# A change to a kernel

A Trainium2 kernel in raw Bass. Each change is traced through the code before it is run; then its result is given, and at the end why.

## The inputs

From the reference program:

~~~python
D_MODEL = 1024
BATCH = 1
SEQ = 256
DEPTH = 2
GRID_W = 64
CTX_LEN = 256
D_FF = 2816
MIX_W = D_MODEL
A_W = MIX_W // 2
B_W = MIX_W - A_W
GMLP_GROUPS = 4
GMLP_CH = A_W // GMLP_GROUPS
GMLP_CHUNK = 128
HGRN_HEADS = 4
HGRN_K = B_W // HGRN_HEADS
HGRN_V = B_W // HGRN_HEADS
HGRN_CHUNK = 64
IN_W = 2 * A_W + 5 * B_W
N_MOD = 9
EPS = 1e-6
POS_THETA = 10000.0
_first_inputs = first_inputs
_narrow_inputs = first_inputs
DEPTH_2 = 1
N_MEM = 256
HEAD_DIM = 64
DIL_PATTERNS = ((128, 1), (512, 4), (2048, 16))
N_GROUPS = len(DIL_PATTERNS)
ATTN_SLOTS = 4
ATTN_HEADS = N_GROUPS * ATTN_SLOTS
ATTN_WIDTH = ATTN_HEADS * HEAD_DIM
ATTN_OUT = ATTN_SLOTS * HEAD_DIM
ROT_DIM = HEAD_DIM // 4
ROPE_THETA = 500000.0
CONV_WIDTH = 768
CONV_K = 3
MEM_HEADS = 4
MEM_HEAD_DIM = 128
MEM_WIDTH = MEM_HEADS * MEM_HEAD_DIM
N_BRANCH = 3
IN_SIZES = (ATTN_WIDTH, ATTN_WIDTH, ATTN_WIDTH, CONV_WIDTH, CONV_WIDTH, CONV_WIDTH,
            MEM_WIDTH, N_BRANCH * D_MODEL)
TOP_K = 2
def setup_inputs(seed=0):
    out = dict(first_inputs(seed))
    for name, value in second_inputs(seed + 1).items():
        if name != "x":
            out[name + "_2"] = value
    return out
def setup_inputs(seed=0):
    import zlib
    import numpy as np
    out = dict(_drawn_inputs(seed))
    spreads = {}
    factors = {'g_mix_2': 3.105,
     'g_mem_2': 8.0,
     'g_qn_attn_2': 8.0,
     'g_kn_attn_2': 8.0,
     'g_qn_mem_2': 8.0,
     'g_kn_mem_2': 8.0,
     'g_ffn_2': 2.985,
     'b_router_group_2': 17.182,
     'b_router_expert_2': 24.445}
    for name, (base, spread) in spreads.items():
        noise = np.random.default_rng([zlib.crc32(name.encode()), seed]).standard_normal(out[name].shape)
        drawn = base * np.exp(spread * noise) if base else spread * noise
        out[name] = __import__('jax').numpy.asarray(drawn.astype(out[name].dtype))
    for name, factor in factors.items():
        out[name] = (out[name] * factor).astype(out[name].dtype)
    return out
~~~

## The kernel

This version passes the check below. Parts that the changes do not touch are left out, as marked.

~~~python
from contextlib import ExitStack, contextmanager
import numpy as np
import concourse.bass as bass
from concourse import mybir
F32 = mybir.dt.float32
I32 = mybir.dt.int32
ALU = mybir.AluOpType
ACT = mybir.ActivationFunctionType
AX = mybir.AxisListType.X
P = 128
D = 1024
KD = D // P
L = 256
T2 = 2 * L
FF = 2816
KF = FF // P
DEPTH = 2
# ... lines 18 to 27 stand in the diff
EXP_FF = 512
# ... lines 29 to 31 left out
WORK = 24064
# ... lines 33 to 37 left out
ROUND = 12582912.0
# ... lines 39 to 45 stand in the diff
for _name, _w in (("b_ada", DEPTH * N_MOD * KD), ("g_norm", DEPTH * 3 * KD), ("g_gmlp", DEPTH * 4), ("lb", 2 * DEPTH * 4),
                  ("g_hgrn", DEPTH * 4), ("g_final", KD), ("g_mix", KD), ("g_mem", KD), ("g_qa", 1), ("g_ka", 1),
# ... lines 48 to 60 left out
        if sem not in self.seen:
            self.seen[sem] = Tally()
        return self.seen[sem]
    def count(self, sem, k=1):
        self.tally(sem).n += k
    def next(self, sem, k=1):
# ... lines 67 to 70 left out
        before = {}
# ... lines 72 to 77 left out
        for sem, k in steps.items():
# ... lines 79 to 97 left out
    return stage[0] in ("ada", "gate", "up", "down", "z", "wo", "mem", "in2", "proj", "out2")
# ... lines 99 to 102 left out
    for stage in main:
# ... lines 104 to 219 left out
        for n, stage in enumerate(plan):
# ... lines 221 to 308 left out
def build(nc, a, out):
    with ExitStack() as ctx:
        def sb(name, shape, dt=F32):
# ... lines 312 to 341 stand in the diff
        off = [0]
        def shaped(v, *shape):
            names = "abcd"[:len(shape)]
            return v if len(shape) == 1 else v.rearrange(
                f"p ({' '.join(names)}) -> p {' '.join(names)}", **dict(zip(names, shape)))
        def part(*shape):
            n = int(np.prod(shape))
# ... lines 349 to 354 stand in the diff
        blk64 = wsbs[:, 6 * L:6 * L + P]
        rot = wsbs[:, 6 * L + P:6 * L + 2 * P]
        zero = wsbs[:, 6 * L + 2 * P:6 * L + 3 * P]
# ... lines 358 to 364 stand in the diff
        ckt = shaped(pmt[:, 10 * P:14 * P], 2, 2, P)
        kt = shaped(pmt[:, 14 * P:16 * P], 2, P)
# ... lines 367 to 373 left out
        og = part(4, L)
        uv_at = off[0]
        uu = part(4, L)
        vg = part(2, 512)
        uv = shaped(work[:, uv_at:uv_at + KD * L], KD, L)
        ex_at = off[0]
        ex = part(2, LEVELS + 2, L)
        sq4 = shaped(work[:, ex_at:ex_at + 4 * L], 4, L)
        r4 = shaped(work[:, ex_at + 4 * L:ex_at + 8 * L], 4, L)
# ... lines 383 to 394 left out
        qm = part(4, L)
# ... lines 396 to 402 stand in the diff
        rwt = part(2, 32)
# ... lines 404 to 423 left out
        ext = shaped(work[:, ext_at:WORK], MOE_SLOTS - SLOTS, SLAB)
        ht = shaped(pmt[:], 2, D)
        su = shaped(pmt[:, 0:4 * L], 2, 2, L)
        tt2 = shaped(pmt[:, 4 * L:8 * L], 2, 2, L)
        wq = shaped(glamask[:], N_QUAD, L)
# ... lines 429 to 435 stand in the diff
        fb_slab = sem("fb_slab")
# ... lines 437 to 446 left out
        x2_done = sem("x2_done")
# ... lines 448 to 464 left out
        fxh = sem("fxh")
        h_done = sem("h_done")
        cond_in = sem("cond_in")
        ctx_in = sem("ctx_in")
        const_in = sem("const_in")
# ... lines 470 to 480 left out
        gm_out = sem("gm_out")
# ... lines 482 to 493 left out
        o_out = sem("o_out")
        osq = sem("osq")
# ... lines 496 to 498 left out
        bo_done = sem("bo_done")
# ... lines 500 to 503 left out
        out_in = sem("out_in")
        xh_done = sem("xh_done")
# ... lines 506 to 520 left out
        wq_mm = sem("wq_mm")
# ... lines 522 to 527 stand in the diff
        wbe_mm = sem("wbe_mm")
# ... lines 529 to 547 left out
        yt_a = sem("yt_a")
        yt_d = sem("yt_d")
        spread = sem("spread")
        fin = sem("fin")
        N_CONST = 10
        def v(name, i0=0, n=1):
            c = VEC[name][0] + i0
# ... lines 555 to 561 stand in the diff
                    yield "gate_up", q, e
                if q + 1 < N_QUAD:
# ... lines 564 to 570 left out
# ... lines 571 to 577 stand in the diff
# ... lines 578 to 587 left out
        def _(sp):
            def first():
                for n, stage in enumerate(plan):
# ... lines 591 to 616 left out
                    else:
                        l, s, j = stage[1:]
                        src = a["w_out"][l * 4 + j]
# ... lines 620 to 626 stand in the diff
                    sp.wait_ge(ev_d, at.proj_at)
                elif j < MOE_SLOTS:
                    sp.wait_ge(fb_slab, at.slabs)
# ... lines 630 to 657 stand in the diff
            for t in range(2):
                last = nc.tensor.transpose(ps[0:N_EXP, 1, t * P:t * P + P], rwt[:, t, :], ident[:])
# ... lines 660 to 665 left out
            for q in range(N_QUAD):
# ... lines 667 to 669 left out
                last = nc.tensor.matmul(ps[:, 2 + (q // 2) % 2, (q % 2) * L:(q % 2) * L + L], sel[:, q, :],
                                        rwT[0:N_EXP, :], start=True, stop=True, skip_group_check=True)
                if q % 2:
# ... lines 673 to 680 stand in the diff
                for kind, q, e in moe_order():
                    if kind == "gate_up":
# ... lines 683 to 689 left out
                        for half in range(2):
                            if g:
                                pe.wait_ge(moe_gu, 2 * (g - 1) + half + 1)
                            for which in range(2):
                                w = moe_ready(j)
                                for c in range(2):
# ... lines 696 to 702 stand in the diff
# ... lines 703 to 715 left out
            def few_tokens():
# ... lines 717 to 745 left out
                def turn_hidden(g):
                    pe.wait_ge(hid_done, g + 1)
                    for c in range(QUAD):
                        last = nc.tensor.transpose(ps[:, g % 2, 256 + c * CAP:256 + c * CAP + CAP],
                                                   hid4[0:CAP, g % 2, c, :], ident[0:CAP, 0:CAP])
                    last.then_inc(tr_mm, 1)
# ... lines 752 to 771 stand in the diff
# ... lines 772 to 774 left out
                for kind, q, e in moe_order():
                    g = q * QUAD + (e or 0)
                    if kind == "gate_up":
# ... lines 778 to 782 left out
# ... lines 783 to 796 stand in the diff
# ... lines 797 to 800 left out
        def _(pe):
            S = Side(pe)
            def first():
# ... lines 804 to 806 left out
                for n, stage in enumerate(plan):
# ... lines 808 to 813 left out
# ... lines 814 to 820 stand in the diff
# ... lines 821 to 834 left out
                    elif kind == "turn":
                        vector = stage[1] * N_MOD + stage[2]
                        pe.wait_ge(ev_a, at.ada_at[stage[1:]])
                        for c in range(2):
                            last = nc.tensor.matmul(ps[:, 4 + vector % 2, L + 8 * c:L + 8 * c + 8],
                                                    adab[:, vector % 2, c * P:c * P + P], v("turn", 0, 8),
# ... lines 841 to 864 stand in the diff
# ... lines 865 to 876 left out
                    elif kind == "wo":
                        l, s, j = stage[1:]
                        pe.wait_ge(gm_out, PASS[l, s] + 1)
                        pe.wait_ge(bo_done, PASS[l, s] + 1)
                        b, w = fresh(), weights()
# ... lines 882 to 888 stand in the diff
# ... lines 889 to 1019 left out
                    elif kind == "xsum":
                        b = fresh()
                        pe.wait_ge(fadd, at.add_at[n])
# ... lines 1023 to 1029 stand in the diff
                        b, w = fresh(), weights()
                        for c in range(2):
                            for k in range(KD):
# ... lines 1033 to 1045 stand in the diff
                        if kind == "out2":
                            src, kn = mg, KD
# ... lines 1048 to 1108 left out
                    elif kind == "mix":
# ... lines 1110 to 1115 left out
                        for j in range(nb):
                            if form == "a":
                                g, tile = divmod(j, 2)
                                hd = g * 4 + slot
                                r0 = 64 * (slot % 2)
                                last = nc.tensor.matmul(ps[r0:r0 + 64, 7, L:L + P], va[:, tile, hd * 64:hd * 64 + 64],
# ... lines 1122 to 1128 stand in the diff
            experts(pe, S)
        @block.scalar
        def _(act):
# ... lines 1132 to 1136 left out
            def first():
                for n, stage in enumerate(plan):
# ... lines 1139 to 1141 left out
                        return at.group[n] % 4
# ... lines 1143 to 1150 stand in the diff
                        act.dma_start(rb[:, 36:44], a["desc"].partition_broadcast(P)).then_inc(const_in, 16)
# ... lines 1152 to 1158 stand in the diff
                        own(nc.scalar.activation(lb1[:, 1], lb1[:, 0], ACT.Abs))
                        own(nc.scalar.activation(lb1[:, 1], lb1[:, 1], ACT.Exp, scale=-1.0))
# ... lines 1161 to 1177 left out
                    elif kind == "z":
# ... lines 1179 to 1189 left out
                        nc.scalar.activation(dst, ps[:, b, :].rearrange("p (c n) -> p c n", c=2), func).then_inc(ev_a, 1)
                    elif kind == "square":
# ... lines 1192 to 1194 left out
                        elif s:
# ... lines 1196 to 1202 stand in the diff
                        r = at.norm_at[n]
                        cols = stream(s)
                        act.wait_ge(finv, r)
                        nc.scalar.activation(rs[:, cols], rs[:, cols], ACT.Sqrt).then_inc(frs, 1)
# ... lines 1207 to 1213 stand in the diff
                        gt1 = ex[:, d, 0:4, :]
                        if d == 0 and (l, s) == (1, 1):
                            act.wait_ge(pv_done, 48)
                        elif d == 0 and PASS[l, s]:
                            act.wait_ge(bo_done, PASS[l, s])
# ... lines 1219 to 1246 left out
                    elif kind == "msquare":
                        act.wait_ge(mem_in, 16)
                        nc.scalar.activation(hid[:, KD:2 * KD, :], hid[:, 0:KD, :], ACT.Square).then_inc(msq, 1)
                    elif kind == "mnorm":
                        act.wait_ge(minv, 1)
                        nc.scalar.activation(rs[:, L:T2], rs[:, L:T2], ACT.Sqrt).then_inc(mrs, 1)
                    elif kind == "mem":
# ... lines 1254 to 1262 stand in the diff
                        p = PASS[l, s]
# ... lines 1264 to 1277 left out
                    elif kind == "head":
                        l, s, hh = stage[1:]
                        if l:
                            act.wait_ge(pv_done, 32 + 4 * hh + 4)
# ... lines 1282 to 1300 stand in the diff
                        nc.scalar.activation(rs[:], rs[:], ACT.Sqrt).then_inc(xrs, 1)
                    elif kind == "norm2":
                        r = at.norm_at[n]
                        act.wait_ge(finv, r)
                        nc.scalar.activation(rs[:, 0:L], rs[:, 0:L], ACT.Sqrt).then_inc(frs, 1)
# ... lines 1306 to 1343 left out
                    elif kind == "mix":
# ... lines 1345 to 1351 left out
                        else:
# ... lines 1353 to 1359 stand in the diff
# ... lines 1360 to 1403 left out
                def outputs(q, j):
                    act.wait_ge(slab_done, moe_0 + j + QUAD)
                    nc.scalar.activation(yt[:, 0:D // 2], ps[:, 2, :], ACT.Copy).then_inc(yt_a, 1)
# ... lines 1407 to 1427 left out
        def _(dve):
# ... lines 1429 to 1433 left out
            def tt(o, i0, i1, op):
                return nc.vector.tensor_tensor(o, i0, i1, op)
            def ts(o, i0, s1, s2, op0, op1=ALU.bypass):
                return nc.vector.tensor_scalar(o, i0, s1, s2, op0, op1)
            def stt(o, i0, s, i1, op0, op1):
                return nc.vector.scalar_tensor_tensor(o, i0, s, i1, op0, op1)
            def first():
# ... lines 1441 to 1455 left out
                for n, stage in enumerate(plan):
# ... lines 1457 to 1469 left out
                    elif kind == "rope":
# ... lines 1471 to 1474 left out
                        for dst, quarter in ((sinn, 0.0), (cosn, 0.25)):
# ... lines 1476 to 1479 left out
                            own(stt(dst[:], rnd, -PI_2, dst[:], mul, add))
# ... lines 1481 to 1487 stand in the diff
                        nc.vector.memset(zero, 0.0).then_inc(zeroed, 1)
# ... lines 1489 to 1513 left out
                    elif kind == "down" and stage[5] == len(DOWN_K) - 1:
                        b = done()
# ... lines 1516 to 1531 stand in the diff
                        sq = squares_of(s, where)
# ... lines 1533 to 1535 left out
                        tt(sq[:, 2 * p:2 * p + 2, :], sq[:, 2 * p:2 * p + 2, :], sq[:, 2 * p - 2:2 * p, :], add).then_inc(fadd, 1)
                    elif kind == "norm":
# ... lines 1538 to 1541 left out
                        ts(rs[:, cols], ps[:, at.group[n] % 4, 0:L], 1.0 / D, EPS, mul, add).then_inc(ev_d, 1)
                        dve.wait_ge(ev_d, at.freed[at.group[n]][1])
# ... lines 1544 to 1550 stand in the diff
                        dve.wait_ge(gate_a, S.next(gate_a))
# ... lines 1552 to 1583 left out
                    elif kind == "gmlp":
# ... lines 1585 to 1592 left out
                        if l:
# ... lines 1594 to 1605 stand in the diff
# ... lines 1606 to 1697 left out
# ... lines 1698 to 1704 stand in the diff
                        dve.wait_ge(osum, p + 1)
                        own(ts(r4, psf[:, 2048:3072].rearrange("p (c n) -> p c n", c=4), 1.0 / P, EPS, mul, add))
                        nc.vector.reciprocal(r4, r4).then_inc(oinv, 1)
# ... lines 1708 to 1720 stand in the diff
                        tt(sq[:, 2 * p:2 * p + 2, :], sq[:, 2 * p:2 * p + 2, :], sq[:, 2 * p - 2:2 * p, :], add).then_inc(gadd, 1)
                    elif kind == "xnorm":
# ... lines 1723 to 1727 left out
                        stt(rs[:, L:T2], ps[:, b, L:T2], 1.0 / D, rs[:, 0:L], mul, mul).then_inc(ev_d, 1)
                        dve.wait_ge(ev_d, at.freed[at.group[n]][1])
                        own(ts(rs[:, L:T2], rs[:, L:T2], EPS, None, add))
                        nc.vector.reciprocal(rs[:, L:T2], rs[:, L:T2]).then_inc(xinv, 1)
# ... lines 1732 to 1741 stand in the diff
                        dve.wait_ge(fsum, r)
                        ts(rs[:, 0:L], ps[:, at.group[n] % 4, 0:L], 1.0 / D, EPS, mul, add).then_inc(ev_d, 1)
                        dve.wait_ge(ev_d, at.freed[at.group[n]][1])
# ... lines 1745 to 1751 stand in the diff
# ... lines 1752 to 1819 left out
# ... lines 1820 to 1826 stand in the diff
# ... lines 1827 to 1877 left out
                                      ).then_inc(wq_d, 1)
# ... lines 1879 to 1884 stand in the diff
# ... lines 1885 to 1891 left out
                for kind, q, e in moe_order():
# ... lines 1893 to 1899 left out
                    for half in range(2):
# ... lines 1901 to 1904 left out
                        dve.wait_ge(slab_done, moe_0 + j + 2 * half + 2)
                        tt(gu[:, g % 5, 2 * half:2 * half + 2, :], tt2[:, half, :, :],
                           ps[:, 2 * half + 1, :].rearrange("p (c n) -> p c n", c=2), ALU.mult).then_inc(moe_gu, 1)
                    if g + 2 < N_EXP:
# ... lines 1909 to 1914 stand in the diff
# ... lines 1915 to 1918 left out
# ... lines 1919 to 1925 stand in the diff
# ... lines 1926 to 1940 left out
                def outputs(j):
                    dve.wait_ge(slab_done, moe_0 + j + 2 * QUAD)
                    nc.vector.tensor_copy(yt[:, D // 2:D], ps[:, 3, :]).then_inc(yt_d, 1)
# ... lines 1944 to 1946 left out
                for kind, q, e in moe_order():
# ... lines 1948 to 1957 left out
# ... lines 1958 to 1966 stand in the diff
                all_tokens()
# ... lines 1968 to 1975 stand in the diff
# ... lines 1976 to 1992 left out
def slabs_of(w, cols=256):
# ... lines 1994 to 2000 left out
    cols = np.tile(np.arange(64), L // 64).astype(f)
# ... lines 2002 to 2006 left out
    pos = np.concatenate(emb, axis=-1).astype(f)
# ... lines 2008 to 2042 left out
    for name, src in (("xin", A["x"][0]), ("ctx", A["ctx"][0]), ("memx", A["mem_2"][0])):
# ... lines 2044 to 2049 left out
    cols = {
        "b_ada": chans_of(A["b_ada"]),
        "g_norm": cat([chans_of(A[n][l]) for l in range(DEPTH) for n in ("norm_ffn1_g", "norm_mix_g", "norm_ffn2_g")], 1),
        "g_gmlp": chans_of(A["gmlp_norm_g"]),
        "lb": cat([chans_of(A["hgrn_lb_fwd"]), chans_of(A["hgrn_lb_bwd"])], 1),
        "g_hgrn": chans_of(A["hgrn_norm_g"]), "g_final": chans_of(A["norm_final_g"]),
# ... lines 2056 to 2105 left out
~~~

## The check

Each version is built for the chip and then run in the instruction-level simulator with its race detector on. The run must end, and the outputs must be finite and agree with the reference within bounds. A version can fail by a data race, a semaphore race, a deadlock, NaN or inf, wrong values, a read of memory that it has not written, or a refusal by the build. The simulator fills memory that was never written with NaN and refuses most reads of bytes that still belong to an earlier tile.

## Change 1, to the kernel above

~~~diff
--- before.py
+++ after.py
@@ -18,10 +18,11 @@
 N_MOD = 9
 HEADS = 4
 EPS = 1e-6
-SLOTS = 4
+SLOTS = 8
 SLAB = KD * 256
 DOWN_K = (8, 7, 7)
 RING = 5
+AHEAD = 3
 PASS = {(0, 1): 0, (0, 0): 1, (1, 0): 2}
 LEVELS = 7
 N_EXP = 32
@@ -39,7 +40,7 @@
 CAP = 32
 QUAD = P // CAP
 N_QUAD = N_EXP // QUAD
-MOE_SLOTS = 12
+MOE_SLOTS = 16
 MOE_SLABS = 6 * N_EXP
 VEC = {}
 _n = 0
@@ -312,30 +313,26 @@
             return ctx.enter_context(nc.sbuf_tensor(name, shape, dt))
         def sem(name):
             return ctx.enter_context(nc.semaphore(name))
-        x = sb("x", [P, KD, T2])
-        h = sb("h", [P, KD, T2])
-        ring = sb("ring", [P, RING, SLAB])
+        x = sb("x", [P, KD, L])
+        h = sb("h", [P, KD, L])
+        ring = sb("ring", [P, AHEAD + RING, SLAB])
         rs = sb("rs", [P, T2])
         vec = sb("vec", [P, N_VEC])
         ident = sb("ident", [P, P])
         ones = sb("ones", [P, P])
-        cvec = sb("cvec", [P, KD, 32])
         mod = sb("mod", [P, DEPTH, N_MOD * KD, 2])
         gmod = sb("gmod", [P, DEPTH, 3, KD, 2])
         glamask = sb("glamask", [P, 2 * 8 * P])
         pmt = sb("pmt", [P, 2 * 8 * P])
         st = sb("st", [P, 4, P])
-        keep = sb("keep", [P, L])
         wsbs = sb("wsbs", [P, DEPTH * 8 * P])
-        sreg = sb("sreg", [P, 8 * P])
         be = sb("be", [P, 2, 8, 2])
         eb = sb("eb", [P, 2, 8, 2])
         lb1 = sb("lb1", [P, 4, 2, 4])
         vms = sb("vms", [P, 16])
         gfm = sb("gfm", [P, KD])
         rb = sb("rb", [P, 36 + 8])
-        cosn = sb("cosn", [P, L])
-        sinn = sb("sinn", [P, L])
+        rw = sb("rw", [P, KD, 36])
         work = sb("work", [P, WORK])
         ps = ctx.enter_context(nc.psum_tensor("ps", [P, 8, 512], F32))
         psf = ps[:].rearrange("p b n -> p (b n)")
@@ -349,6 +346,13 @@
             off[0] += n
             assert off[0] <= WORK, off[0]
             return shaped(work[:, off[0] - n:off[0]], *shape)
+        xs = (x, shaped(ring[:, 1, :], KD, L))
+        hs = (h, shaped(ring[:, 2, :], KD, L))
+        sreg = ring[:, 0, 0:8 * P]
+        cosn = ring[:, 0, 8 * P:8 * P + L]
+        sinn = ring[:, 0, 8 * P + L:8 * P + 2 * L]
+        cvec = shaped(ring[:, 0, 8 * P + 2 * L:8 * P + 3 * L], KD, 32)
+        keep = ring[:, 0, 8 * P + 3 * L:8 * P + 4 * L]
         ws = shaped(wsbs[:, 0:DEPTH * 4 * P], DEPTH, 4, P)
         bs = shaped(wsbs[:, DEPTH * 4 * P:], DEPTH, 4, P)
         amask = shaped(wsbs[:, 0:6 * L], 2, 3 * L)
@@ -358,7 +362,6 @@
         states = shaped(sreg[:], 8, P)
         opart = shaped(sreg[:], 4, L)
         posi = sreg[:, 0:L].bitcast(I32)
-        rw = shaped(sreg[:, 0:KD * 36], KD, 36)
         pm = shaped(pmt[:, 0:8 * P], 8, P)
         pms = shaped(pmt[:, 8 * P:10 * P], 2, P)
         adab = shaped(pmt[:, 10 * P:14 * P], 2, L)
@@ -396,7 +399,7 @@
         va = part(2, 768)
         cx = part(3, 6, L)
         gt = part(24, L)
-        km = x[:, 0:4, L:T2]
+        km = xs[1][:, 0:4, :]
         off[0] = 0
         lg = part(2, 36)
         ra = part(12, 2, 8)
@@ -429,7 +432,7 @@
         sel_flat = wsbs[0:N_EXP, 0:N_QUAD * P]
         sel = sel_flat.rearrange("p (q n) -> p q n", n=P)
         wbe = shaped(wsbs[:, N_QUAD * P:N_QUAD * P + 2 * L], 2, L)
-        selw = shaped(keep[0:N_EXP, 0:2 * P], 2, P)
+        selw = shaped(wsbs[0:N_EXP, N_QUAD * P + 2 * L:N_QUAD * P + 2 * L + 2 * P], 2, P)
         sc = shaped(pmt[:, 0:2 * 3 * L], 2, 3 * L)
         pt = shaped(glamask[:, 0:2 * 3 * L], 2, 3 * L)
         w_full = [sem(f"w_full{i}") for i in range(RING)]
@@ -522,6 +525,7 @@
         wq_a = sem("wq_a")
         wq_d = sem("wq_d")
         moe_full = [sem(f"moe_full{i}") for i in range(MOE_SLOTS // QUAD)]
+        moe_last = [sem(f"moe_last{i}") for i in range(4)]
         moe_s = sem("moe_s")
         moe_gu = sem("moe_gu")
         selw_done = sem("selw_done")
@@ -555,7 +559,7 @@
             return vec[:, c:c + n]
         def moe_slot(j):
             k = j % MOE_SLOTS
-            return ext[:, k, :] if k < 2 * QUAD else ring[:, k - 2 * QUAD, :]
+            return ext[:, k, :] if k < 2 * QUAD else ring[:, k - 2 * QUAD + QUAD if k < 3 * QUAD else k - 3 * QUAD, :]
         def moe_order():
             for q in range(N_QUAD):
                 for e in range(0 if q == 0 else 1, QUAD):
@@ -571,7 +575,7 @@
         def stream(s):
             return slice(s * L, s * L + L)
         def squares_of(s, where):
-            return uv if where == "uv" else h[:, :, stream(s)]
+            return uv if where == "uv" else hs[s][:, :, :]
         def order_of(d):
             return (1, 0) if d else (0, 1)
         def early_late(view, d):
@@ -620,7 +624,7 @@
                     k = at.slab[n]
                     if k >= RING:
                         sp.wait_ge(fb_slab, k - RING + 1)
-                    sp.dma_start(ring[:, k % RING, 0:width], src).then_inc(w_full[k % RING], 16)
+                    sp.dma_start(ring[:, AHEAD + k % RING, 0:width], src).then_inc(w_full[k % RING], 16)
             first()
             for j in range(0, MOE_SLABS, QUAD):
                 if j < 2 * QUAD:
@@ -630,28 +634,35 @@
                 else:
                     sp.wait_ge(slab_done, j - MOE_SLOTS + QUAD)
                 g = j // QUAD
-                dst = ext[:, QUAD * (g % 3):QUAD * (g % 3) + QUAD, :] if g % 3 < 2 else ring[:, 0:QUAD, :]
-                sp.dma_start(dst, a["w_moe"][g]).then_inc(moe_full[g % 3], 16)
-            sp.wait_ge(fin, 1)
-            n = 1
-            sp.dma_start(out, x[:, :, 0:L]).then_inc(out_in, 16)
-            sp.wait_ge(out_in, 16 * n)
+                k = g % 4
+                dst = ext[:, QUAD * k:QUAD * k + QUAD, :] if k < 2 else ring[:, QUAD * (3 - k):QUAD * (3 - k) + QUAD, :]
+                if j + QUAD < MOE_SLABS:
+                    sp.dma_start(dst, a["w_moe"][g]).then_inc(moe_full[k], 16)
+                    continue
+                for i in range(4):
+                    cols = slice(i * 2 * L, i * 2 * L + 2 * L)
+                    sp.dma_start(dst[:, :, cols], a["w_moe"][g][:, :, cols]).then_inc(moe_last[i], 16)
+            for half in range(2):
+                blk = slice(half * KD // 2, half * KD // 2 + KD // 2)
+                sp.wait_ge(fin, half + 1)
+                sp.dma_start(out[:, blk, :], xs[0][:, blk, :]).then_inc(out_in, 16)
+            sp.wait_ge(out_in, 32)
         def experts(pe, S):
             for t in range(2):
                 for k in range(KD):
                     if t == 0:
                         pe.wait_ge(xh_done, k + 1)
-                    last = nc.tensor.matmul(ps[:, t, 0:36], h[:, k, t * P:t * P + P], rw[:, k, :],
+                    last = nc.tensor.matmul(ps[:, t, 0:36], hs[0][:, k, t * P:t * P + P], rw[:, k, :],
                                             start=(k == 0), stop=(k == KD - 1))
             last.then_inc(rt_p, 1)
             pe.wait_ge(zeroed, 1)
             for b in range(4):
-                nc.tensor.matmul(ps[:, 4 + b, :], zero, x[:, 0, :], start=True, stop=False, skip_group_check=True)
+                nc.tensor.matmul(ps[:, 4 + b, :], zero, xs[0][:, 0:2, :], start=True, stop=False, skip_group_check=True)
             for t in range(2):
                 if t:
                     pe.wait_ge(ht_out, S.next(ht_out))
                 for k in range(KD):
-                    last = nc.tensor.transpose(psf[:, D + k * P:D + k * P + P], h[:, k, t * P:t * P + P], ident[:])
+                    last = nc.tensor.transpose(psf[:, D + k * P:D + k * P + P], hs[0][:, k, t * P:t * P + P], ident[:])
                 last.then_inc(ht_tp, 1)
             pe.wait_ge(ht_out, S.next(ht_out))
             pe.wait_ge(rt_used, S.next(rt_used))
@@ -673,8 +684,12 @@
                     last.then_inc(wq_mm, 1)
             pe.wait_ge(wq_a, S.next(wq_a))
             pe.wait_ge(wq_d, S.next(wq_d))
-            def moe_ready(j):
-                pe.wait_ge(moe_full[j // QUAD % 3], 16 * (j // MOE_SLOTS + 1))
+            def moe_ready(j, part=3):
+                if j + QUAD < MOE_SLABS:
+                    pe.wait_ge(moe_full[j // QUAD % 4], 16 * (j // MOE_SLOTS + 1))
+                else:
+                    for i in range(part + 1):
+                        pe.wait_ge(moe_last[i], 16)
                 return moe_slot(j)
             def all_tokens():
                 j = 0
@@ -696,7 +711,7 @@
                                     for k in range(KD):
                                         last = nc.tensor.matmul(ps[:, 2 * half + which, c * L:c * L + L],
                                                                 w[:, k * 256 + c * P:k * 256 + c * P + P],
-                                                                h[:, k, 0:L], start=(k == 0), stop=(k == KD - 1),
+                                                                hs[0][:, k, :], start=(k == 0), stop=(k == KD - 1),
                                                                 skip_group_check=True)
                                 last.then_inc(slab_done, 1)
                                 j += 1
@@ -752,20 +767,19 @@
                 def down(q, j):
                     pe.wait_ge(hv_out, QUAD * (q + 1))
                     for half in range(2):
-                        w = [moe_ready(j + half * QUAD + e) for e in range(QUAD)]
+                        if half and q + 1 == N_QUAD:
+                            spread_half(q, 0)
                         for k in range(4):
+                            w = [moe_ready(j + half * QUAD + e, k) for e in range(QUAD)]
                             for e in range(QUAD):
                                 last = nc.tensor.matmul(ps[e * CAP:e * CAP + CAP, 2 + half, :], hv[:, q % 2, e, k, :],
                                                         w[e][:, k * 512:k * 512 + 512],
                                                         start=(k == 0), stop=(k == 3), skip_group_check=True)
                         last.then_inc(slab_done, QUAD)
-                def spread_quad(q):
+                def spread_half(q, half):
                     pe.wait_ge(pick_wd, q + 1)
-                    for c in range(KD):
-                        if c == 0:
-                            pe.wait_ge(yt_a, q + 1)
-                        elif c == 4:
-                            pe.wait_ge(yt_d, q + 1)
+                    pe.wait_ge(yt_d if half else yt_a, q + 1)
+                    for c in range(4 * half, 4 * half + 4):
                         last = nc.tensor.matmul(ps[:, 4 + c // 2, (c % 2) * L:(c % 2) * L + L], yt[:, c * P:c * P + P],
                                                 pick_w[:, q % 2, :], start=False, stop=False, skip_group_check=True)
                     last.then_inc(spread, 1)
@@ -783,14 +797,15 @@
                         if g:
                             turn_hidden(g - 1)
                         if e == 1 and q:
-                            spread_quad(q - 1)
+                            spread_half(q - 1, 0)
+                            spread_half(q - 1, 1)
                         j += QUAD
                     else:
                         if q + 1 == N_QUAD:
                             turn_hidden(N_EXP - 1)
                         down(q, j)
                         j += 2 * QUAD
-                spread_quad(N_QUAD - 1)
+                spread_half(N_QUAD - 1, 1)
             pe.wait_ge(rt_max, S.next(rt_max))
             most = pe.value_load(count[0:1, 0:1], min_val=0, max_val=L)
             with pe.If(most > CAP):
@@ -814,7 +829,7 @@
                     def weights():
                         k = at.slab[n]
                         pe.wait_ge(w_full[k % RING], 16 * (k // RING + 1))
-                        return ring[:, k % RING, :]
+                        return ring[:, AHEAD + k % RING, :]
                     def h_ready(k):
                         if 8 * at.h_norms[n] > h_seen:
                             pe.wait_ge(h_done, 8 * (at.h_norms[n] - 1) + k + 1)
@@ -841,24 +856,23 @@
                                                     start=True, stop=True, skip_group_check=True)
                         last.then_inc(turned, 1)
                     elif kind in ("gate", "up") or (kind == "z" and stage[3] not in (4, 5, 6, 7)):
-                        cols = stream(stage[2])
+                        cols = stage[2]
                         b, w = fresh(), weights()
                         for c in range(2):
                             for k in range(KD):
                                 if c == 0:
                                     h_ready(k)
                                 last = nc.tensor.matmul(ps[:, b, c * L:c * L + L], w[:, k * L + c * P:k * L + c * P + P],
-                                                        h[:, k, cols], start=(k == 0), stop=(k == KD - 1))
+                                                        hs[cols][:, k, :], start=(k == 0), stop=(k == KD - 1))
                         last.then_inc(fb_slab, 1)
                         h_seen = max(h_seen, 8 * at.h_norms[n])
                     elif kind == "z":
-                        c0 = L * stage[2]
                         b, w = fresh(), weights()
                         for t in range(2):
                             for k in range(KD):
                                 if t == 0:
                                     h_ready(k)
-                                last = nc.tensor.matmul(ps[:, b, t * L:t * L + L], h[:, k, c0 + t * P:c0 + t * P + P],
+                                last = nc.tensor.matmul(ps[:, b, t * L:t * L + L], hs[stage[2]][:, k, t * P:t * P + P],
                                                         w[:, k * L:k * L + L], start=(k == 0), stop=(k == KD - 1))
                         last.then_inc(fb_slab, 1)
                         h_seen = max(h_seen, 8 * at.h_norms[n])
@@ -882,7 +896,7 @@
                         for c in range(2):
                             for k in range(KD):
                                 last = nc.tensor.matmul(ps[:, b, c * L:c * L + L], w[:, k * L + c * P:k * L + c * P + P],
-                                                        h[:, k, stream(s)], start=(k == 0), stop=(k == KD - 1))
+                                                        hs[s][:, k, :], start=(k == 0), stop=(k == KD - 1))
                         last.then_inc(fb_slab, 1)
                     elif kind == "sum":
                         s, where = stage[1:]
@@ -1023,7 +1037,7 @@
                         pe.wait_ge(gadd, 3)
                         for e in range(2):
                             for k in (6, 7):
-                                last = nc.tensor.matmul(ps[:, b, e * L:e * L + L], ones[:], h[:, k, stream(e)],
+                                last = nc.tensor.matmul(ps[:, b, e * L:e * L + L], ones[:], hs[e][:, k, :],
                                                         start=(k == 6), stop=(k == 7))
                         last.then_inc(xsum, 1)
                     elif kind == "in2" and stage[1] != "va":
@@ -1033,13 +1047,13 @@
                                 if c == 0 and stage[1:] == ("qk", 0):
                                     pe.wait_ge(x2_done, k + 1)
                                 last = nc.tensor.matmul(ps[:, b, c * L:c * L + L], w[:, k * L + c * P:k * L + c * P + P],
-                                                        h[:, k, 0:L], start=(k == 0), stop=(k == KD - 1))
+                                                        hs[0][:, k, :], start=(k == 0), stop=(k == KD - 1))
                         last.then_inc(fb_slab, 1)
                     elif kind == "in2":
                         b, w = fresh(), weights()
                         for t in range(2):
                             for k in range(KD):
-                                last = nc.tensor.matmul(ps[:, b, t * L:t * L + L], h[:, k, t * P:t * P + P],
+                                last = nc.tensor.matmul(ps[:, b, t * L:t * L + L], hs[0][:, k, t * P:t * P + P],
                                                         w[:, k * L:k * L + L], start=(k == 0), stop=(k == KD - 1))
                         last.then_inc(fb_slab, 1)
                     elif kind in ("proj", "out2"):
@@ -1122,7 +1136,7 @@
                                                         pt[:, u % 2, j * P:j * P + P], start=(j == 0), stop=(j == nb - 1))
                             else:
                                 last = nc.tensor.matmul(ps[:, 7, L:L + P],
-                                                        x[:, 4 + 2 * j + slot // 2, L + (slot % 2) * P:L + (slot % 2) * P + P],
+                                                        xs[1][:, 4 + 2 * j + slot // 2, (slot % 2) * P:(slot % 2) * P + P],
                                                         pt[:, u % 2, j * P:j * P + P], start=(j == 0), stop=(j == nb - 1))
                         last.then_inc(un_o, 1)
             first()
@@ -1143,8 +1157,8 @@
                     if kind == "consts":
                         for dst, name in ((ident, "ident"), (keep, "keep"), (glamask, "glamask"), (ws, "ws")):
                             act.dma_start(dst[:], a[name]).then_inc(const_in, 16)
-                        act.dma_start(x[:, :, 0:L], a["xin"]).then_inc(const_in, 16)
-                        act.dma_start(h[:, :, 0:L], a["pos"]).then_inc(const_in, 16)
+                        act.dma_start(xs[0][:, :, :], a["xin"]).then_inc(const_in, 16)
+                        act.dma_start(hs[0][:, :, :], a["pos"]).then_inc(const_in, 16)
                         act.dma_start(bs.rearrange("p l g t -> p (l g t)"), a["bs"].partition_broadcast(P)
                                       ).then_inc(const_in, 16)
                         act.dma_start(rb[:, 0:36], a["rb"].partition_broadcast(P)).then_inc(const_in, 16)
@@ -1152,7 +1166,7 @@
                         act.dma_start(posi, a["positions"].partition_broadcast(P)).then_inc(const_in, 16)
                     elif kind == "late":
                         act.wait_ge(bo_done, 3)
-                        for dst, name in ((amask, "amask"), (blk64, "blk64"), (rot, "rot"), (rw, "rw")):
+                        for dst, name in ((amask, "amask"), (blk64, "blk64"), (rot, "rot"), (rw[:], "rw")):
                             act.dma_start(dst, a[name]).then_inc(late_in, 16)
                     elif kind == "bounds":
                         act.wait_ge(start_d, 1)
@@ -1196,7 +1210,7 @@
                             act.wait_ge(ctx_in, 32)
                         else:
                             act.wait_ge(start_d, 2)
-                        nc.scalar.activation(squares_of(s, where)[:, 2 * p:2 * p + 2, :], x[:, 2 * p:2 * p + 2, stream(s)],
+                        nc.scalar.activation(squares_of(s, where)[:, 2 * p:2 * p + 2, :], xs[s][:, 2 * p:2 * p + 2, :],
                                              ACT.Square).then_inc(fsq, 1)
                     elif kind == "norm":
                         l, s, i = stage[1:]
@@ -1207,7 +1221,7 @@
                         act.wait_ge(mod_done, 5 * l + (1, 3, 4)[i])
                         for k in range(KD):
                             act.wait_ge(fxh, 8 * (r - 1) + k + 1)
-                            nc.scalar.activation(h[:, k, cols], h[:, k, cols], ACT.Identity, scale=gmod[:, l, i, k, s:s + 1],
+                            nc.scalar.activation(hs[s][:, k, :], hs[s][:, k, :], ACT.Identity, scale=gmod[:, l, i, k, s:s + 1],
                                                  bias=mod[:, l, 3 * i * KD + k, s:s + 1]).then_inc(h_done, 1)
                     elif kind == "gates":
                         l, s, d = stage[1:]
@@ -1254,9 +1268,9 @@
                         b = done()
                         j = stage[1]
                         if j < 2:
-                            dst = x[:, 2 * j:2 * j + 2, L:T2]
+                            dst = xs[1][:, 2 * j:2 * j + 2, :]
                         else:
-                            dst = x[:, 4:8, L:T2].rearrange("p (t j) c -> p t j c", t=2)[:, :, j - 2, :]
+                            dst = xs[1][:, 4:8, :].rearrange("p (t j) c -> p t j c", t=2)[:, :, j - 2, :]
                         nc.scalar.activation(dst, ps[:, b, :].rearrange("p (c n) -> p c n", c=2), ACT.Copy).then_inc(ev_a, 1)
                     elif kind == "score" and stage[4] == 0:
                         l, s, hd, t = stage[1:]
@@ -1282,19 +1296,19 @@
                             dst = opart[:, hh, :]
                         else:
                             act.wait_ge(hd_done, 8 * PASS[l, s] + 2 * hh + 2)
-                            dst = h[:, 4 + hh, stream(s)]
+                            dst = hs[s][:, 4 + hh, :]
                         nc.scalar.activation(dst, ps[:, 6, 0:L], ACT.Copy).then_inc(o_out, 1)
                     elif kind == "osquare":
                         l, s = stage[1:]
                         act.wait_ge(o_out, 16 if l else 4 * PASS[l, s] + 4)
-                        nc.scalar.activation(sq4, h[:, 4:8, stream(s)], ACT.Square).then_inc(osq, 1)
+                        nc.scalar.activation(sq4, hs[s][:, 4:8, :], ACT.Square).then_inc(osq, 1)
                     elif kind == "osum":
                         act.wait_ge(oinv, PASS[stage[1:]] + 1)
                         nc.scalar.activation(r4, r4, ACT.Sqrt).then_inc(ors, 1)
                     elif kind == "gsquare":
                         p = stage[1]
                         for k in (2 * p, 2 * p + 1):
-                            last = nc.scalar.activation(h[:, k, L:T2], x[:, k, 0:L], ACT.Square, scale=v("g_final", k))
+                            last = nc.scalar.activation(hs[1][:, k, :], xs[0][:, k, :], ACT.Square, scale=v("g_final", k))
                         last.then_inc(gsq, 1)
                     elif kind == "xnorm":
                         act.wait_ge(xinv, 1)
@@ -1353,7 +1367,7 @@
                             nc.scalar.activation(om[:, slot, t * P:t * P + P], ps[:, 7, L:L + P], ACT.Copy).then_inc(un_out, 1)
             act.dma_start(cvec[:], a["cvec"]).then_inc(cond_in, 16)
             act.dma_start(vec[:], a["vec"]).then_inc(cond_in, 16)
-            act.dma_start(x[:, :, L:T2], a["ctx"]).then_inc(ctx_in, 16)
+            act.dma_start(xs[1][:, :, :], a["ctx"]).then_inc(ctx_in, 16)
             act.dma_start(ones[:], a["ones"]).then_inc(ctx_in, 16)
             act.wait_ge(cond_in, 32)
             nc.scalar.activation(cvec[:], cvec[:], ACT.Silu).then_inc(silu_c, 1)
@@ -1481,7 +1495,7 @@
                             own(stt(dst[:], rnd, -PI_3, dst[:], mul, add))
                             own(ts(dst[:], dst[:], quarter * TWO_PI, PI_MAX, add, ALU.min))
                             own(ts(dst[:], dst[:], -PI_MAX, None, ALU.max))
-                        tt(x[:, :, 0:L], x[:, :, 0:L], h[:, :, 0:L], add).then_inc(start_d, 1)
+                        tt(xs[0][:, :, :], xs[0][:, :, :], hs[0][:, :, :], add).then_inc(start_d, 1)
                         dve.wait_ge(start_d, 2)
                     elif kind == "late":
                         dve.wait_ge(bo_done, 3)
@@ -1516,16 +1530,16 @@
                         l, s, j, p = stage[1:5]
                         dve.wait_ge(mod_done, 5 * l + (2, 5)[j])
                         for c in range(2):
-                            last = stt(x[:, 2 * p + c, stream(s)], ps[:, b, c * L:c * L + L],
-                                       mod[:, l, (2, 8)[j] * KD + 2 * p + c, s:s + 1], x[:, 2 * p + c, stream(s)], mul, add)
+                            last = stt(xs[s][:, 2 * p + c, :], ps[:, b, c * L:c * L + L],
+                                       mod[:, l, (2, 8)[j] * KD + 2 * p + c, s:s + 1], xs[s][:, 2 * p + c, :], mul, add)
                         last.then_inc(ev_d, 1)
                     elif kind == "wo":
                         b = done()
                         l, s, p = stage[1:]
                         dve.wait_ge(ev_d, at.turn_at[l, 5])
                         for c in range(2):
-                            last = stt(x[:, 2 * p + c, stream(s)], ps[:, b, c * L:c * L + L],
-                                       mod[:, l, 5 * KD + 2 * p + c, s:s + 1], x[:, 2 * p + c, stream(s)], mul, add)
+                            last = stt(xs[s][:, 2 * p + c, :], ps[:, b, c * L:c * L + L],
+                                       mod[:, l, 5 * KD + 2 * p + c, s:s + 1], xs[s][:, 2 * p + c, :], mul, add)
                         last.then_inc(ev_d, 1)
                     elif kind == "square" and stage[2]:
                         s, p, where = stage[1:]
@@ -1544,7 +1558,7 @@
                         nc.vector.reciprocal(rs[:, cols], rs[:, cols]).then_inc(finv, 1)
                         dve.wait_ge(frs, r)
                         for k in range(KD):
-                            tt(h[:, k, cols], x[:, k, cols], rs[:, cols], mul).then_inc(fxh, 1)
+                            tt(hs[s][:, k, :], xs[s][:, k, :], rs[:, cols], mul).then_inc(fxh, 1)
                     elif kind == "gates":
                         l, s, d = stage[1:]
                         f, k, gt1, gt2 = lf[:, d, :, :], kk[:, d, :, :], ex[:, d, 0:4, :], ex[:, d, 4:8, :]
@@ -1594,12 +1608,12 @@
                             last.then_inc(gm_read, 1)
                             continue
                         own(last)
-                        tt(h[:, 0:4, stream(s)], pm.rearrange("p (g t) c -> p g (t c)", g=4), uu, mul).then_inc(gm_out, 1)
+                        tt(hs[s][:, 0:4, :], pm.rearrange("p (g t) c -> p g (t c)", g=4), uu, mul).then_inc(gm_out, 1)
                         dve.wait_ge(gm_out, p + 1)
                     elif kind == "gout":
                         dve.wait_ge(gm_read, 1)
                         dve.wait_ge(ev_a, at.z_at[1, 0, 13])
-                        tt(h[:, 0:4, 0:L], pm.rearrange("p (g t) c -> p g (t c)", g=4), uu, mul).then_inc(gm_out, 1)
+                        tt(hs[0][:, 0:4, :], pm.rearrange("p (g t) c -> p g (t c)", g=4), uu, mul).then_inc(gm_out, 1)
                         dve.wait_ge(gm_out, 3)
                     elif kind == "decay":
                         l, s, hd = stage[1:]
@@ -1698,7 +1712,7 @@
                     elif kind == "cinter":
                         hh = stage[1]
                         dve.wait_ge(hd_done, 16 + hh + 1)
-                        tt(h[:, 4 + hh, 0:L], opart[:, hh, :], ps[:, 6, 0:L], add).then_inc(o_out, 1)
+                        tt(hs[0][:, 4 + hh, :], opart[:, hh, :], ps[:, 6, 0:L], add).then_inc(o_out, 1)
                     elif kind == "osum":
                         l, s = stage[1:]
                         p = PASS[l, s]
@@ -1708,13 +1722,13 @@
                         dve.wait_ge(ev_a, at.z_at[l, s, 13])
                         dve.wait_ge(ors, p + 1)
                         for hh in range(4):
-                            last = stt(h[:, 4 + hh, stream(s)], h[:, 4 + hh, stream(s)], v("g_hgrn", l * 4 + hh), r4[:, hh, :],
+                            last = stt(hs[s][:, 4 + hh, :], hs[s][:, 4 + hh, :], v("g_hgrn", l * 4 + hh), r4[:, hh, :],
                                        mul, mul)
                         own(last)
-                        tt(h[:, 4:8, stream(s)], h[:, 4:8, stream(s)], og, mul).then_inc(bo_done, 1)
+                        tt(hs[s][:, 4:8, :], hs[s][:, 4:8, :], og, mul).then_inc(bo_done, 1)
                     elif kind == "gsquare" and stage[1]:
                         p = stage[1]
-                        sq = h[:, :, L:T2]
+                        sq = hs[1][:, :, :]
                         dve.wait_ge(gsq, p + 1)
                         if p > 1:
                             dve.wait_ge(gadd, p - 1)
@@ -1732,10 +1746,10 @@
                         dve.wait_ge(xrs, 1)
                         own(tt(both, rs[:, 0:L], rs[:, L:T2], mul))
                         for k in range(KD):
-                            stt(h[:, k, 0:L], x[:, k, 0:L], gfm[:, k:k + 1], both, mul, mul).then_inc(x2_done, 1)
+                            stt(hs[0][:, k, :], xs[0][:, k, :], gfm[:, k:k + 1], both, mul, mul).then_inc(x2_done, 1)
                         dve.wait_ge(x2_done, KD)
                         for k in range(KD):
-                            last = stt(x[:, k, 0:L], x[:, k, 0:L], v("g_final", k), rs[:, 0:L], mul, mul)
+                            last = stt(xs[0][:, k, :], xs[0][:, k, :], v("g_final", k), rs[:, 0:L], mul, mul)
                         own(last)
                     elif kind == "norm2":
                         r = at.norm_at[n]
@@ -1745,7 +1759,7 @@
                         nc.vector.reciprocal(rs[:, 0:L], rs[:, 0:L]).then_inc(finv, 1)
                         dve.wait_ge(frs, r)
                         for k in range(KD):
-                            stt(h[:, k, 0:L], x[:, k, 0:L], v("g_ffn", k), rs[:, 0:L], mul, mul).then_inc(xh_done, 1)
+                            stt(hs[0][:, k, :], xs[0][:, k, :], v("g_ffn", k), rs[:, 0:L], mul, mul).then_inc(xh_done, 1)
                     elif kind == "nsum":
                         i = stage[1]
                         dve.wait_ge(nq_sum, i + 1)
@@ -1820,7 +1834,7 @@
                     elif kind == "out2":
                         b = done()
                         j = stage[1]
-                        tt(x[:, 2 * j:2 * j + 2, 0:L], x[:, 2 * j:2 * j + 2, 0:L],
+                        tt(xs[0][:, 2 * j:2 * j + 2, :], xs[0][:, 2 * j:2 * j + 2, :],
                            ps[:, b, :].rearrange("p (c n) -> p c n", c=2), add).then_inc(ev_d, 1)
             dve.wait_ge(cond_in, 32)
             first()
@@ -1879,6 +1893,10 @@
             dve.wait_ge(wq_a, 2)
             dve.wait_ge(wq_d, 2)
             moe_0 = 0
+            def finish(half):
+                blk = slice(4 * half, 4 * half + 4)
+                tt(xs[0][:, blk, :], xs[0][:, blk, :],
+                   psf[:, 2048 + 1024 * half:3072 + 1024 * half].rearrange("p (c n) -> p c n", c=4), ALU.add).then_inc(fin, 1)
             def all_tokens():
                 def row_of(g):
                     if g >= 2:
@@ -1909,6 +1927,8 @@
                         row_of(g + 2)
                     j += QUAD
                 dve.wait_ge(slab_done, moe_0 + MOE_SLABS)
+                finish(0)
+                finish(1)
             def few_tokens():
                 def pick(q):
                     own(ts(taken[:, 0, :], wq[:, q, :], 0.0, None, ALU.is_gt))
@@ -1919,7 +1939,7 @@
                     ts(pick_s, rank, v("slot"), None, ALU.is_equal).then_inc(pick_done, 1)
                     dve.wait_ge(pick_done, q + 1)
                     if q >= 2:
-                        dve.wait_ge(spread, q - 1)
+                        dve.wait_ge(spread, 2 * (q - 1))
                     tt(pick_w[:, q % 2, :], pick_s[:, 0, :], wq[:, q, :], ALU.mult).then_inc(pick_wd, 1)
                 def gathered(q):
                     dve.wait_ge(hg_pe, 2 * q + 2)
@@ -1958,9 +1978,14 @@
                     else:
                         if q + 1 == N_QUAD:
                             turned(N_EXP - 1)
-                        outputs(j)
+                        else:
+                            outputs(j)
                         j += 2 * QUAD
-                dve.wait_ge(spread, N_QUAD)
+                dve.wait_ge(spread, 2 * N_QUAD - 1)
+                finish(0)
+                outputs(MOE_SLABS - 2 * QUAD)
+                dve.wait_ge(spread, 2 * N_QUAD)
+                finish(1)
             most = dve.value_load(count[0:1, 0:1], min_val=0, max_val=L)
             own_before = S.tally(dve_own).n
             with dve.If(most > CAP):
@@ -1968,8 +1993,6 @@
             with dve.Else():
                 S.tally(dve_own).n = own_before
                 few_tokens()
-            tt(x[:, :, 0:L], x[:, :, 0:L], psf[:, 2048:4096].rearrange("p (c n) -> p c n", c=KD), ALU.add
-               ).then_inc(fin, 1)
         @block.gpsimd
         def _(pool):
             for stage in plan:
~~~

### Trace

**Step 1. The hunks in order.**
- Constants: `SLOTS` 4→8, `AHEAD = 3`, `MOE_SLOTS` 12→16.
- SBUF: `x` and `h` are halved and `ring` has 8 slabs. `cvec`, `keep`, `sreg`, `cosn`, `sinn`, the second stream of `x` and that of `h` become views of ring slabs 0, 1, 2. `rw` gets its own tensor.
- `km` becomes `xs[1][:, 0:4, :]`, and `selw` moves into `wsbs`.
- Semaphores: `moe_last[0..3]` are new and `moe_full` grows to 4.
- `moe_slot`, `squares_of`, and the stage loads at `AHEAD + k % RING`.
- SP: expert loads by `g % 4`, last group in four column pieces, output in two halves.
- PE: `hs`/`xs` operands, zero matmul operand, `moe_ready(j, part)`, `down`, `spread_half`.
- ACT and DVE: operand renames; `finish(half)`; `spread` counts doubled; last `outputs` moved.

**Step 2. Space.** Old changed tensors: 16384+16384+40960+1024+1024+4096+2048 = 81920 B. New: 8192+8192+65536+1152 = 83072 B. The rest is `rs` 2048, `ident` and `ones` 1024, `mod` 1152, `gmod` 384, `glamask` 8192, `pmt` 8192, `st` 2048, `wsbs` 8192, `be` and `eb` 256, `lb1` 128, `vms` 64, `gfm` 32, `rb` 176, `work` 96256, which make 128144. The sum is 211216 plus `vec`. The Trainium skill's SBUF page gives 224 KiB less 16 KiB scratch, about 208 KiB, so about 1,600 B remain, or about 400 columns. The printed `VEC` entries take 144+48+8+16+8+8+8+8+1+1 = 250. The others are left out; those named (`g_ffn`, `turn`, `slot` and a few gains) are small. It should fit, with slight uncertainty.

**Step 3. Do the views in slab 0 overlap?** `sreg` is 0:1024, `cosn` 1024:1280, `sinn` 1280:1536, `cvec` 1536:1792 (8·32 = 256), `keep` 1792:2048. They fill one slab of 2048 exactly. Slabs 1 and 2 hold [8,256] each. Stage loads use `AHEAD + k % RING`, slabs 3..7, and `weights()` returns the same index. Nothing in the stage loop loads slabs 0..2.

**Step 4. Do `moe_slot` and the loader agree?** Slots 0..7 are `ext`, still 16-8 = 8 slabs. k=8 gives ring 8-8+4 = 4, k=11 gives 7, k=12 gives 0, k=15 gives 3. The loader for `g % 4 == 2` writes `ring[4:8]`, for 3 `ring[0:4]`. They match.

**Step 5. May group 3 overwrite slabs 0..3 too early?** It now loads once `fb_slab` reaches `at.slabs`. That count covers every stage slab, `out2` among them, and slab 3 is a stage slot. Slab 1 holds `km` and the memory values, read by PE for scores and `mix`. `out2` multiplies `mg`, which is built from those results, and PE matmuls complete in order. `cosn`, `sinn`, `keep`, `opart` and the `gsquare` squares in `hs[1]` feed values consumed before `mg` exists. After `out2`, `norm2` and the router use `hs[0]`, `xs[0]`, `rs` and `rw`, none of them in the ring. The `fb_slab` wait closes this through that chain.

**Step 6. `rw` and `selw`.** `rw` is written by the "late" DMA with `rw[:]` under `late_in`, and read in `experts`. `selw` covers `wsbs` columns 1024+512 = 1536 to 1792. `blk64` is 1536:1664, `rot` 1664:1792, `zero` 1792:1920, so it stops short of `zero` and reuses `blk64` and `rot`. Those are attention operands, read by PE before `experts`. The write of `selw` is in a line left out; its neighbours `sel` and `wbe` lie over `amask` in the same way. No printed line makes the reuse early.

**Step 7. Zero matmul.** `xs[0][:, 0:2, :]` is [P,2,256] against an output of 512 columns. Counts agree (512, one bank), the data are finite, and `xh_done` puts the read after the `out2` writes to x. The Trainium skill does not say that the dims must be shaped alike; this leaves a small doubt about a builder check.

**Step 8. Expert weight counts.** There are 192/4 = 48 groups. Group 0: `moe_full[0]` ≥ 16. Group 4 (j=16): SP waits `slab_done` ≥ 4, and PE `moe_full[0]` ≥ 32. Group 46 (j=184): 16·12 on `moe_full[2]`. Group 47 (j=188, k=3): SP waits `slab_done` ≥ 176, the end of group 43, its predecessor in `ring[0:4]`; the pieces use `moe_last[0..3]`. Does the consumer take these columns? Last `down` has j=184, half 1 reads slabs 188..191 at `k * 512`, exactly piece k, after `moe_last[0..k]` ≥ 16. `all_tokens` takes the default part 3 and waits for all four. Each semaphore has one DMA, so 16 means all landed.

**Step 9. Spread counts.** Quads 0..6 give two increments each, 14 in all, issued at `e == 1` of the next quad. In the last `down`: half 0 goes to bank 2 and `slab_done` reaches 188; `spread_half(7, 0)` waits `yt_a` ≥ 8, and makes 15. Half 1 writes bank 3, then `spread_half(7, 1)` waits `yt_d` ≥ 8, and makes 16. `pick_w` reuse: q=2 waits 2, both halves of quad 0; q=7 waits 12, both halves of quad 5.

**Step 10. Is there a cycle at the end?** DVE does `turned(31)`, waits `spread` ≥ 15, which needs only ACT's `outputs` at `slab_done` 188. Then `finish(0)`, then `outputs(184)` at 192, which PE reaches without DVE. Then `yt_d` 8 frees `spread_half(7, 1)`, and DVE waits 16. No cycle in the printed lines. The ACT call order, and any `spread` wait there, are left out.

**Step 11. Bank use at the end.** `finish(0)` reads `psf` 2048:3072, banks 4 and 5, while PE writes bank 3: different banks, as the PSUM page requires. Channels 0..3 went to banks 4 and 5, 4..7 to 6 and 7. PE enters 6 and 7 only after `yt_d`, and DVE reads them after 16. ACT reads bank 2 while PE waits for it. For `yt`, the earlier spreads precede the `slab_done` that each writer awaits.

**Step 12. Output.** `finish` raises `fin` twice in both branches; the removed final `tt` leaves no orphan wait. SP takes blocks 0:4 at 1 and 4:8 at 2, disjoint from what DVE still writes. Two DMAs share `out_in`, but the only wait is 32, the full total, so no partial sum can meet it.

**Step 13. Renames.** `hs[cols]` with `cols = stage[2]` is an integer index; in "norm" `cols` stays a slice for `rs`. `c0` vanishes with its only printed use. `const_in` still counts ten DMAs.

**Step 14. Weighing.** No printed line yields a fault. Remaining doubts are the tight space, the operand shape in Step 7 and unseen ACT lines. The riskiest new access is group 3's load over `ring[0:4]`, closed by `sp.wait_ge(fb_slab, at.slabs)`. The forecast is that the version should pass.

Verdict before the run: it passes the check (chance of passing: 83 in 100).

### Result

The version passed the check. It also gave the right result on a Trainium2 chip.

## Why change 1 passed

A near version failed with a semaphore race:

~~~text
SemaphoreRace: PE (I-14824) waits for semaphore $196 moe_full3 >= 192, which can be met by SP (I-986) (incremented it to 192) and also by SP (I-989) (incremented it to 240): on hardware the wait may pass after either.
~~~

From that version to this one:

~~~diff
--- before.py
+++ after.py
@@ -526,4 +526,5 @@
         wq_d = sem("wq_d")
         moe_full = [sem(f"moe_full{i}") for i in range(MOE_SLOTS // QUAD)]
+        moe_last = [sem(f"moe_last{i}") for i in range(4)]
         moe_s = sem("moe_s")
         moe_gu = sem("moe_gu")
@@ -641,5 +642,5 @@
                 for i in range(4):
                     cols = slice(i * 2 * L, i * 2 * L + 2 * L)
-                    sp.dma_start(dst[:, :, cols], a["w_moe"][g][:, :, cols]).then_inc(moe_full[k], 16)
+                    sp.dma_start(dst[:, :, cols], a["w_moe"][g][:, :, cols]).then_inc(moe_last[i], 16)
             for half in range(2):
                 blk = slice(half * KD // 2, half * KD // 2 + KD // 2)
@@ -685,6 +686,9 @@
             pe.wait_ge(wq_d, S.next(wq_d))
             def moe_ready(j, part=3):
-                last = part if j + QUAD >= MOE_SLABS else 0
-                pe.wait_ge(moe_full[j // QUAD % 4], 16 * (j // MOE_SLOTS + 1 + last))
+                if j + QUAD < MOE_SLABS:
+                    pe.wait_ge(moe_full[j // QUAD % 4], 16 * (j // MOE_SLOTS + 1))
+                else:
+                    for i in range(part + 1):
+                        pe.wait_ge(moe_last[i], 16)
                 return moe_slot(j)
             def all_tokens():
~~~

The easiest place to break is the last expert group, now loaded by four DMAs that SP issues with no wait between them. `down` consumes column piece `k` before the later pieces need to have landed. What keeps this right is `.then_inc(moe_last[i], 16)` with `pe.wait_ge(moe_last[i], 16)`: each semaphore receives one DMA, so 16 means that this piece has landed whole.

The near version put all four pieces on `moe_full[k]`. Group 47 has `k` = 3. Groups 3 to 43 on that semaphore make 11 loads, or 176, and the pieces bring it to 192, 208, 224 and 240. The near wait for piece 0 was 16·(11 + 1 + 0) = 192. The message names exactly this wait and two SP increments, to 192 and to 240: the wait may pass after either, so it does not identify the first piece.

The deciding rule comes from the Trainium skill's DMA page: completion is not in issue order, engines finish independently, and DMAs in flight that share a semaphore can fill each other's count. Early increments from later pieces could therefore let the wait pass with piece 0 incomplete. The near version on a chip: not run.

The trace in hindsight. The forecast was right. Step 8 decided it: it followed group 47 to `moe_last[0..k]` and gave the reason, one DMA per semaphore. The result settles the open doubts of Step 2 (space, with the rest of `VEC` unprinted) and Step 7 (operand shape) for this kernel. Step 6 rested on an unprinted write of `selw`, Step 10 on an unprinted ACT call order. Step 5 argued the reuse of slabs 0 to 2 through attention lines that are partly left out. The pass agrees with all three.

To carry over. When one load is split into several DMAs issued without waits and consumed piece by piece, check that each partial wait has a semaphore that no DMA in flight beyond those it counts can raise; a rising count on a shared one does not say which piece landed.
